# A change to a kernel

A Trainium2 kernel in Tile. Each change is traced through the code before it is run; then its result is given, and at the end why.

## The inputs

From the reference program:

~~~python
D_MODEL = 1024
BATCH = 1
SEQ = 1024
DEPTH = 1
GRID_W = 64
CTX_LEN = 256
MIX_WIDTH = D_MODEL
POOL_WIDTH = MIX_WIDTH // 2
N_POOL_GROUPS = 4
POOL_GROUP_DIM = POOL_WIDTH // N_POOL_GROUPS
POOL_WINDOWS = (2, 4, 8, 16)
ATTN_WIDTH = MIX_WIDTH - POOL_WIDTH
N_HEADS = 8
HEAD_DIM = ATTN_WIDTH // N_HEADS
NA_KH = 8
NA_KW = 16
NA_QB = 16
NA_KB = 32
NA_NCB = GRID_W // NA_QB
D_FF = 4 * D_MODEL
N_MOD = 6
EPS = 1e-6
kernel_name = 'hybrid_pool_natten_dit_block'
_drawn_inputs = setup_inputs
def setup_inputs(seed: int = 0) -> dict:
    key = jax.random.key(seed)
    ks = jax.random.split(key, 17)
    D = D_MODEL
    nrm = jax.random.normal
    return {
        'x': nrm(ks[0], (BATCH, SEQ, D), jnp.float32),
        'c': nrm(ks[1], (BATCH, D), jnp.float32),
        'ctx': nrm(ks[2], (BATCH, CTX_LEN, D), jnp.float32),
        'c_ctx': nrm(ks[3], (D,), jnp.float32),
        'w_mod': nrm(ks[4], (DEPTH, D, N_MOD * D), jnp.float32) * (0.5 * D ** -0.5),
        'b_mod': nrm(ks[5], (DEPTH, N_MOD * D), jnp.float32) * 0.02,
        'g_pre_mix': 1.0 + 0.1 * nrm(ks[6], (DEPTH, D), jnp.float32),
        'g_post_mix': 1.0 + 0.1 * nrm(ks[7], (DEPTH, D), jnp.float32),
        'g_pre_mlp': 1.0 + 0.1 * nrm(ks[8], (DEPTH, D), jnp.float32),
        'g_post_mlp': 1.0 + 0.1 * nrm(ks[9], (DEPTH, D), jnp.float32),
        'w_in': nrm(ks[10], (DEPTH, D, POOL_WIDTH + 3 * ATTN_WIDTH), jnp.float32) * D ** -0.5,
        'pool_w': nrm(ks[11], (DEPTH, N_POOL_GROUPS, POOL_GROUP_DIM, POOL_GROUP_DIM), jnp.float32) * POOL_GROUP_DIM ** -0.5,
        'pool_scale': 1.0 + 0.1 * nrm(ks[12], (DEPTH, POOL_WIDTH), jnp.float32),
        'rpb': 0.1 * nrm(ks[13], (DEPTH, N_HEADS, 2 * NA_KH - 1, 2 * NA_KW - 1), jnp.float32),
        'w_out': nrm(ks[14], (DEPTH, MIX_WIDTH, D), jnp.float32) * MIX_WIDTH ** -0.5,
        'w_mlp_in': nrm(ks[15], (DEPTH, D, D_FF), jnp.float32) * D ** -0.5,
        'w_mlp_out': nrm(ks[16], (DEPTH, D_FF, D), jnp.float32) * D_FF ** -0.5,
    }
def setup_inputs(seed=0):
    import zlib
    import numpy as np
    out = dict(_drawn_inputs(seed))
    spreads = {}
    factors = {'rpb': 8.0}
    for name, (base, spread) in spreads.items():
        noise = np.random.default_rng([zlib.crc32(name.encode()), seed]).standard_normal(out[name].shape)
        drawn = base * np.exp(spread * noise) if base else spread * noise
        out[name] = __import__('jax').numpy.asarray(drawn.astype(out[name].dtype))
    for name, factor in factors.items():
        out[name] = (out[name] * factor).astype(out[name].dtype)
    return out
~~~

## The kernel

This version passes the check below. Parts that the changes do not touch are left out, as marked.

~~~python
from contextlib import ExitStack, contextmanager
from itertools import chain, islice
import numpy as np
import concourse.bass as bass
import concourse.tile as tile
from concourse import mybir
from concourse.masks import make_identity
from concourse._compat import with_exitstack
F32 = mybir.dt.float32
F32R = mybir.dt.float32r
AF = mybir.ActivationFunctionType
ALU = mybir.AluOpType
PSUM = bass.MemoryType.PSUM
DRAM = bass.MemoryType.DRAM
P = 128
# ... lines 16 to 22 left out
HD = 64
# ... lines 24 to 29 left out
QR, QC = 16, 8
NM = GW // QC
NLOC = 3 * P
NKEY = NLOC + CTX
# ... lines 34 to 47 left out
def _edge_table():
    e = np.zeros((len(WINDOWS), 16), np.float32)
    for g, w in enumerate(WINDOWS):
# ... lines 51 to 64 left out
def hybrid_block(ctx, tc, x, ctx_in, w_mod, b_mod, gp1, gp2, w_in, pool_w, rpb, w_out, w1, w2, vectors,
# ... lines 66 to 76 left out
    def sm(name, n, bufs=1):
        return small.tile([P, n], F32, tag=name.split("_")[0], name=name, bufs=bufs)
# ... lines 79 to 81 left out
    def in_order(*engines):
# ... lines 83 to 85 left out
        yield last
# ... lines 87 to 94 left out
    tiles = lambda a: a.rearrange("(r m c) d -> m r c d", r=QR, m=NM)
    xg, og = tiles(x), tiles(out)
    ident = cst("ident", [P, P])
    make_identity(nc, ident)
# ... lines 99 to 103 left out
        nc.scalar.activation(junk, src, AF.Square, scale=D ** -0.5, accum_out=ms)
    def rsqrt_of(name, ms, more=None):
        v = sm(f"v{name}", 1, 4)
# ... lines 107 to 110 left out
        r = sm(f"r{name}", 1, 4)
        nc.gpsimd.tensor_tensor(r, v, nhalf, ALU.pow)
        return r
    def high_part(src, hi, factor=1.0):
        if factor == 1.0:
            nc.scalar.copy(hi, src)
        else:
            nc.scalar.activation(hi, src, AF.Copy, scale=factor)
    def low_part(src, hi, lo, factor=1.0):
# ... lines 120 to 123 left out
    def split(src, hi, lo, factor=1.0):
# ... lines 125 to 131 left out
    def step_split(src, hi, lo, factor=1.0):
# ... lines 133 to 147 left out
    def add_to(to, more):
        nc.gpsimd.dma_start(to, more, accum_op=add)
# ... lines 150 to 153 left out
    def three(ps, ahi, alo, bhi, blo, first, last, more=False):
# ... lines 155 to 157 left out
    def modulated(tmp, name, src, scale, shift, hi, lo, n, on_act=False, kept=None):
        h = tmp.tile([P, 512], F32, tag="t", name=f"{name}t", bufs=7)[:, :n] if kept is None else kept
        if on_act:
            nc.scalar.activation(h, src, AF.Identity, bias=shift, scale=scale)
            nc.scalar.copy(hi, h)
# ... lines 163 to 175 left out
    def mod_sum(name, c, alloc, sT):
        acc = mod_begin(name, c, alloc)
        yield acc
        for k in range(KT):
            mod_add(acc, mod_part(name, c, k), sT, k)
            yield acc
# ... lines 182 to 208 left out
    with tc.tile_pool(name="ps1", bufs=6, space=PSUM) as ps1, tc.tile_pool(name="tmp1", bufs=3) as tmp:
# ... lines 210 to 241 left out
        se = sm("se", 16)
# ... lines 243 to 249 left out
        def squares(name, t):
            jk = page(f"jk{name}")
            ms = sm(f"ms_{name}", 1, 4)
# ... lines 253 to 257 left out
        def spare(ps, n):
            for _ in range(n):
                nc.tensor.transpose(ps, ident, ident)
        def turned(pts, ns, ks):
            for k in ks:
                for n in ns:
                    nc.tensor.transpose(pts[k][:, (n % 4) * P : (n % 4 + 1) * P], xn[n][:, k * P : (k + 1) * P], ident)
        def by_bands(copy, h, ks):
            for k in ks:
                if xT[k] is None:
                    xT[k] = page(f"xT{k}")
                to = xT[k].rearrange("p (m r c) -> p m r c", m=NM, r=QR)[:, :, 8 * h : 8 * h + 8]
                copy(to, pts[h][k].rearrange("p (r m c) -> p m r c", m=NM, c=QC))
        on_act, on_dve = nc.scalar.copy, nc.vector.tensor_copy
# ... lines 272 to 312 left out
        def mod_kept(q, pm):
            mr = tmp.tile([P, 256], F32, tag="mrow", name=f"mrow{q}", bufs=2)
            nc.scalar.copy(mr, pm[:, :256])
# ... lines 316 to 321 left out
        def shift_scale(q, mr):
# ... lines 323 to 326 left out
            hs = slice(2 * q, 2 * q + 2)
            for v in range(2):
                nc.vector.tensor_tensor(a1[v][:, hs], pv[:, 1, v], b_sc[:, hs], add)
                nc.vector.tensor_tensor(a1[v][:, hs], a1[v][:, hs], g1c[:, hs], mul)
                if q < 2:
                    nc.vector.tensor_tensor(s1[v][:, hs], pv[:, 0, v], b_sh[:, hs], add)
                else:
                    nc.vector.scalar_tensor_tensor(s1[v][:, hs], pv[:, 0, v], -1.0, b_sh[:, hs], mul, sub)
# ... lines 335 to 344 left out
        def some_sums(b, js, k):
            h = hx[b][k]
            hi, lo = h[:, :512], h[:, 512:]
            for n, (low, r) in enumerate(((0, hi), (1, hi), (0, lo))):
# ... lines 349 to 351 left out
        def kept_sums(b, j):
            if up[j] is None:
                up[j] = page(f"u{j}")
            nc.scalar.copy(up[j].rearrange("p (r m c) -> p m r c", r=QR, m=NM)[:, 4 * b : 4 * b + 4],
# ... lines 356 to 368 left out
        nc.scalar.copy(wu0h, raw_u[0])
# ... lines 370 to 380 left out
        for q in range(4):
# ... lines 382 to 394 left out
            if q == 2:
                for i, t in enumerate(cp):
                    squares(f"c{i}", t)
                for i, t in enumerate(cp):
# ... lines 399 to 407 left out
        def stored_sum(name, place, a, b):
            stored[name] = dram.tile([P, 4, 512], F32, tag=f"tok{name}", name=f"tok{name}")
            for i, (to, ai, bi) in enumerate(zip(quarter(place), quarter(a), quarter(b))):
                nc.vector.tensor_tensor(to, ai, bi, add)
                nc.sync.dma_start(stored[name][:, i], to)
                yield
# ... lines 414 to 431 left out
        for _ in stored_sum("S1", "A22", "A21", "A22"):
            pass
# ... lines 434 to 436 left out
        for _ in stored_sum("S3", "A21", "A21", "A11"):
            pass
        combined_more("T1", "B11")
        sums = chain(stored_sum("S2", "A11", "A22", "A11"), stored_sum("S4", "A12", "A12", "A11"))
        for _ in islice(sums, 4):
            pass
# ... lines 443 to 446 left out
        for k in range(KT):
            for i in range(2):
                o = (k % 2) * 256 + i * P
                nc.tensor.transpose(pct[k // 2][:, o : o + P], cp[i][:, k * P : (k + 1) * P], ident)
# ... lines 451 to 462 left out
        for what, n in (("w", 0), ("c", 0), ("c", 1), ("s", 2), ("c", 2), ("c", 3), ("w", 1), ("c", 4), ("c", 5), ("w", 2),
# ... lines 464 to 469 left out
            else:
                for _ in islice(sums, n):
                    pass
        for j in (2, 3):
            kept_sums(1, j)
        for _ in sums:
            pass
        rest = []
        def background(n):
            for _ in range(n):
                while rest:
                    try:
                        next(rest[0])
# ... lines 483 to 486 left out
        kept_row = dram.tile([P, D], F32, tag="row", name="row")
        def mod_parts(name, c, n):
            accs[name] = mod_begin(name, c, page)
            yield
            for k in range(n):
# ... lines 492 to 494 left out
                yield
        def column_sums(name, acc, to, bank):
            nc.scalar.copy(acc[:, :256], mod_sums_of(name, acc, bank))
            mod_out(name, acc)
            nc.gpsimd.dma_start(to, gates[name].rearrange("o (k p) -> p (o k)", p=P))
# ... lines 500 to 545 left out
        def context_keys(j, ks):
            if j not in pkc:
                pkc[j] = bank(f"pkc{j}")
            for k in ks:
                hi, lo = (wk(wgt, k, n, j * P, P) for n in range(2))
                products = [(pkc[j][:, :512], hi, hc[k][2]), (pkc[j][:, :CTX], lo, hc[k][0])]
                for n, (ps, w, h) in enumerate(products if k < KT - 1 else products[::-1]):
                    nc.tensor.matmul(ps, w, h, start=(k == 0 and n == 0), stop=(k == KT - 1 and n == 1))
        def context_kept(j):
            nc.scalar.copy(kc[:, j], pkc[j][:, :CTX])
# ... lines 556 to 595 left out
        with tc.issue_after(last[ET.DVE]), tc.issue_after(last[ET.Activation]):
            for i in range(2):
                ps = bank(f"pvc{i}")
                token_group(ps, wgt, ctx_tok(i))
                nc.scalar.copy(vcp[:, i * 512 : (i + 1) * 512], ps)
# ... lines 601 to 614 left out
        def token_operand(name, raw):
            rows_of[name] = []
            for i in range(4):
# ... lines 618 to 620 left out
                yield
        order = ("B11", "B21", "T2", "T1", "B22")
        pairs = [(n, of) for n in order for of in "KQ"] + [("T3", "K"), ("T4", "K"), ("T3", "Q"), ("T4", "Q")]
        raws, weights = {}, {}
        def pair_load(i):
            n, of = pairs[i]
            raws[i] = load(f"w{of}{n}", combined[n, of] if (n, of) in combined else weight_block(n, of))
        def pair_split(i):
            n, of = pairs[i]
            scale = 1.0 if of == "K" else -HD ** -0.5
            weights[n, of] = high_low(f"w{of}{n}", raws.pop(i), scale if n == "B11" else -scale)
        rows = [("sc", 4, k) for k in range(4, KT)] + [("a", 2, k) for k in range(KT)]
        def row_load(i):
            raws[rows[i]] = mod_part(*rows[i])
        def row_sum(i):
            name, _, k = rows[i]
            if name not in accs:
                accs[name] = mod_begin(name, 2, page)
            mod_add(accs[name], raws.pop(rows[i]), sx, k)
        plan = ("ww", "wr", "wr", "wr", "r", "wr", "r", "wr", "r", "w", "", "wr", "", "wr", "r", "w", "r", "w", "", "w", "", "w")
        turns = {"w": iter([(pair_load, pair_split, i) for i in range(len(pairs))]),
                 "r": iter([(row_load, row_sum, i) for i in range(len(rows))])}
        ring = [next(turns[c]) for c in "".join(plan)]
        assert next(turns["r"], None) is None and next(turns["w"], None) is None
        loads, uses = iter(ring), iter(ring)
        def fetch(n=1):
            for get, _, i in islice(loads, n):
                get(i)
        def use(step):
            for _, put, i in islice(uses, len(plan[step + 1]) if step + 1 < len(plan) else 0):
                put(i)
                fetch()
        def seventh(ps, j, a, w, begin):
            hi, lo = w
            for k in range(4):
                o = k * 256 + j * P
                three(ps, hi[:, o : o + P], lo[:, o : o + P], *rows_of[a][k], begin and k == 0, k == 3, more=not begin)
        vp = [page(f"v{i}") for i in range(4)]
        sraw = {}
        for n, m in enumerate((4, 5, 6, 7, 0, 1, 2, 3)):
            ps = bank(f"pv{m}")
            token_group(ps, wgt, lat_tok(m // 4, m % 4))
            nc.scalar.copy(vp[m // 2][:, (m % 2) * 512 : (m % 2) * 512 + 512], ps)
            with in_order(ET.SP) as loaded:
                background(2 if n < 3 else 1 if n < 7 else 0)
            if 2 <= n < 6:
                difference_split(n - 2)
            if n == 1:
                with tc.issue_after(last[ET.SP]):
                    sraw["S2"] = token_raw("S2")
            if 3 <= n < 7:
                pool_out(n - 3)
            if n == 0:
                combined_more("T2", "T1")
            if n == 4:
                with tc.issue_after(loaded[ET.SP]):
                    combined_copy("T3", "B22")
                    combined_copy("T4", "B21")
            if n == 6:
                combined_more("T3", "B12")
                combined_more("T4", "T2")
            if n == 6:
                fetch(4)
                for _ in token_operand("S2", sraw["S2"]):
                    pass
                sraw["S1"] = token_raw("S1")
        vb = [vp[m // 2][:, (m % 2) * 512 : (m % 2) * 512 + 512] for m in range(NM)]
        tabs, msk = [], []
        def mask_page():
            mskp = page("msk")[:, : 2 * NLOC]
            nc.sync.dma_start(mskp, mask)
            msk.append(mskp.rearrange("p (a i r c) -> p a i r c", a=2, i=3, r=QR))
        def tables(j):
            if j < 2:
                tabs.append([page(f"tab{j}{e}") for e in range(2)])
                for t in tabs[j]:
                    nc.gpsimd.memset(t[:, NLOC:NKEY], 0.0)
            u = wraw.tile([P, 1024], F32, tag="raw", name="U0w") if j == 0 else page(f"U{j}")
            u = u.rearrange("p (e t) -> p e t", e=2)
            for e in range(2):
                base = rpb.offset + (2 * j + e) * TR * TC
                nc.sync.dma_start(u[:, e, :ULEN], bass.AP(tensor=rpb.tensor, offset=base,
                                                                 ap=[[TC, QR], [1, QC], [1, ULEN]]))
            for e in range(2):
                uv = u[:, e, : QR * TC].rearrange("p (r c) -> p r c", c=TC)
                t = tabs[j % 2][e]
                for a, o in ((1, 0), (0, NKEY)):
                    for i in range(3):
                        nc.gpsimd.tensor_tensor(
                            t[:, o + i * P : o + (i + 1) * P].rearrange("p (r c) -> p r c", c=QC),
                            msk[0][:, a, i], uv[:, :, i * QC : (i + 1) * QC], sub)
        kT, qT = [None] * 4, [[None] * 2 for _ in range(4)]
        by_tile = lambda t: t.rearrange("p (m t) -> p m t", t=P)
        query = lambda j, b: by_tile(qT[j][b])[:, :, ::-1]
        def result(of, j, b):
            if of == "K":
                if kT[j] is None:
                    kT[j] = page(f"kT{j}")
                return kT[j][:, b * 512 : (b + 1) * 512]
            if qT[j][b] is None:
                i = j - j % 2
                qp = page(f"q{b}_{i}")
                qT[i][b], qT[i + 1][b] = qp[:, :512], qp[:, 512:]
            return query(j, b)
        operand = {"P1": ("A11", "B11"), "P2": ("A12", "B21"), "P6": ("S2", "T2"), "P5": ("S1", "T1"), "P3": ("S4", "B22"),
                   "P7": ("S3", "T3"), "P4": ("A22", "T4")}
        def kept_product(name, of, j, src):
            out = lambda i, b: result(of, i + j, b)
            if of == "Q":
                src = by_tile(src)
            if name == "P1":
                nc.scalar.copy(out(0, 1), src)
            elif name == "P2":
                nc.scalar.copy(out(0, 0), src)
            elif name == "P6":
                nc.vector.tensor_tensor(out(0, 1), src, out(0, 1), add)
            elif name == "P5":
                nc.vector.tensor_tensor(out(2, 1), out(0, 1), src, sub)
            elif name == "P3":
                nc.vector.tensor_tensor(out(2, 0), src, out(0, 1), sub)
            elif name == "P7":
                nc.vector.tensor_tensor(out(2, 1), out(2, 1), src, sub)
            else:
                nc.vector.tensor_tensor(out(0, 1), src, out(0, 1), sub)
        def half_product(name, of, j, banks):
            a, w = operand[name]
            seventh(banks[j], j, a, weights[w, of], name not in ("P2", "P3", "P4"))
        products = [(n, of) for n in ("P1", "P2", "P6", "P5", "P3") for of in "KQ"] + [("P7", "K"), ("P4", "K")]
        pool_order.__exit__(None, None, None)
        with in_order(ET.PE, ET.Pool, ET.Activation, ET.DVE, ET.SP) as pooling:
            banks = {of: [bank(f"p{of}{j}") for j in range(2)] for of in "KQ"}
            use(-1)
            for step, (n, of, j) in enumerate([(n, of, j) for n, of in products for j in range(2)]):
                half_product(n, of, j, banks[of])
                use(step)
                if step in (5, 9, 17):
                    name = {5: "S1", 9: "S4", 17: "S3"}[step]
                    parts = token_operand(name, sraw[name])
                if step in (5, 7, 9, 11, 17, 19):
                    next(parts)
                    next(parts)
                if step in (7, 11):
                    name = {7: "S4", 11: "S3"}[step]
                    sraw[name] = token_raw(name)
                if step == 14:
                    mask_page()
                if step == 20:
                    tables(0)
                if step in (21, 22):
                    for g in range(2):
                        pool_mixed(2 * (step - 21) + g)
                kept_product(n, of, j, banks[of][j])
    with (
        tc.tile_pool(name="ps_s", bufs=2, space=PSUM) as ps_s,
        tc.tile_pool(name="ps_o", bufs=1, space=PSUM) as ps_o,
        tc.tile_pool(name="att", bufs=1) as att,
    ):
        bank = lasting
        units = [(j, m) for j in range(4) for m in range(NM)]
        probs, least, sums, shares, turns, turned, fifths, heads = {}, {}, {}, {}, {}, {}, {}, {}
        pa, pz = (ps_o.tile([P, 512], F32, tag=n, name=n) for n in ("pa", "pz"))
        sides = (pa[:, 256:448], pz[:, :192])
        def scores(i):
            j, m = units[i]
            inner = 0 < m < NM - 1
            n = NKEY if inner else 4 * P
            o = 1 if m == 0 else 0
            q = qT[j][m // 4]
            cols = slice((m % 4) * P, (m % 4 + 1) * P)
            heads = [slice(e * HD, (e + 1) * HD) for e in range(2)]
            S = [ps_s.tile([P, 1024], F32, tag="S", name=f"S{j}_{m}_{e}") for e in range(2)]
            if inner:
                parts = ((128, kT[j][:, (m - 1) * P : (m + 2) * P]), (512, kc[:, j, :]))
            else:
                parts = ((0, kc[:, j, :]), (256, kT[j][:, (m + o - 1) * P : (m + o + 1) * P]))
            for c0, keys in parts:
                for e, hs in enumerate(heads):
                    nc.tensor.matmul(S[e][:, c0 : c0 + keys.shape[1]], q[hs, cols], keys[hs], start=True, stop=True)
            halves = lambda a: a.rearrange("p (a b) -> p a b", a=2)
            for e in range(2):
                t = tabs[j % 2][e]
                sp = att.tile([P, NKEY], F32, tag="sp", name=f"sp{j}_{m}_{e}", bufs=6)[:, :n]
                if inner:
                    s, bt, to = S[e][:, 128:768], t[:, :NKEY], sp
                else:
                    s, to = halves(S[e][:, 0:512]), halves(sp)
                    if o:
                        bt = halves(t[:, 2 * P : 8 * P])[:, :, P:]
                    else:
                        bt = halves(t[:, NLOC : NLOC + 512])
                nm = sm(f"nm_{i}_{e}", 1, 6)
                nc.vector.tensor_tensor_reduce(out=to, in0=s, in1=bt, scale=1.0, scalar=BIG, op0=add, op1=ALU.min,
                                               accum_out=nm)
                probs[i, e] = sp
                least[i, e] = nm
        def exps(i, e):
            if e == 0:
                sums[i] = sm(f"su_{i}", 2, 4)
            sp = probs[i, e]
            nc.scalar.activation(sp, sp, AF.Exp, bias=least[i, e], scale=-1.0, accum_out=sums[i][:, e : e + 1])
        def share(i):
            ri = sm(f"ri_{i}", 2, 2)
            nc.vector.reciprocal(ri, sums[i])
            shares[i] = att.tile([P, P], F32, tag="ri", name=f"rb{i}", bufs=2)
            nc.vector.tensor_copy(shares[i].rearrange("p (e t) -> p e t", e=2),
                                  ri.rearrange("p (e o) -> p e o", o=1).to_broadcast([P, 2, HD]))
        def turn(i):
            inner = 0 < units[i][1] < NM - 1
            t = [bank(f"T{i}_{h}") for h in range(2)]
            turned[i] = t
            halves = [slice(h * HD, (h + 1) * HD) for h in range(2)]
            def both(to, src):
                for h, hs in enumerate(halves):
                    nc.tensor.transpose(to(h), src(hs), ident[hs, hs])
            both(lambda h: sides[h][:, :HD], lambda hs: shares[i][hs])
            for e in range(2 if inner else 0):
                both(lambda h: sides[h][:, (e + 1) * HD : (e + 2) * HD], lambda hs: probs[i, e][hs, 4 * P : 5 * P])
            for c in range(4):
                for e in range(2):
                    o = (4 * e + c) * HD
                    both(lambda h: t[h][:, o : o + HD], lambda hs: probs[i, e][hs, c * P : (c + 1) * P])
        def fifth_kept(i):
            n = (3 if 0 < units[i][1] < NM - 1 else 1) * HD
            fifths[i] = att.tile([P, 384], F32, tag="px", name=f"px{i}", bufs=4).rearrange("p (h t) -> p h t", h=2)
            for h in range(2):
                nc.scalar.copy(fifths[i][:, h, :n], sides[h][:, :n])
        def turn_kept(i, h, copy):
            if h == 0:
                turns[i] = page(f"pt{i}").rearrange("p (e i t) -> p e i t", e=2, i=4)
            copy(turns[i].rearrange("p e i t -> p (e i) t")[:, :, h * HD : (h + 1) * HD],
                 turned[i][h].rearrange("p (a t) -> p a t", a=8))
        def values(i):
            j, m = units[i]
            vc = [vcp[:, 0:512], vcp[:, 512:1024]]
            if 0 < m < NM - 1:
                vs = vb[m - 1 : m + 2] + vc
            else:
                o = 1 if m == 0 else 0
                vs = vc + vb[m + o - 1 : m + o + 1]
            cols = slice((i % 2) * P, (i % 2 + 1) * P)
            for c, v in enumerate(vs):
                for e in range(2):
                    f = (2 * j + e) * HD
                    nc.tensor.matmul(pa[e * HD : (e + 1) * HD, cols], v[:, f : f + HD],
                                     turns[i][:, e, c] if c < 4 else fifths[i][:, :, (e + 1) * HD : (e + 2) * HD],
                                     start=(c == 0), stop=(c == len(vs) - 1))
        def weighed(i):
            j, m = units[i]
            if m == 0:
                heads[j] = page(f"f{j}")
            to = heads[j].rearrange("p (m h t) -> p m h t", h=2, t=HD)[:, m, ::-1, ::-1]
            nc.vector.tensor_tensor(to, pa[:, (i % 2) * P : (i % 2 + 1) * P].rearrange("p (h t) -> p h t", h=2),
                                    fifths[i][:, :, :HD], mul)
        N = len(units)
        kks = (0, 1, 2, 3)
        raw_o, wo = {}, {}
        LOADS, HALVES = (8, 16, 26, 28), (12, 14, 20, 22, 32, 33, 33, 34)
        lows = []
        def high(src, hi, lo):
            nc.scalar.copy(hi, src)
            lows.append(lambda: nc.vector.tensor_tensor(lo, src, hi.bitcast(F32), sub))
        def low():
            while lows:
                lows.pop(0)()
        def mixed_split(j):
            mp = mix["A12"][j] = page(f"mix0_{4 + j}", F32R)
            high(heads[j][:, :512], mp[:, :512], mp[:, 512:])
        def weight_split(n):
            kk, cs = kks[n // 2], slice(n % 2 * 512, n % 2 * 512 + 512)
            if n % 2 == 0:
                wo[kk] = [whl.tile([P, 1024], F32R, tag="hl", name=f"wo0_{kk}{x}") for x in "hl"]
            hi, lo = wo[kk]
            high(raw_o[0, kk][:, cs], hi[:, cs], lo[:, cs])
        def weight_load(h, kk):
            raw_o[h, kk] = page(f"wor{h}_{kk}")
            nc.sync.dma_start(raw_o[h, kk].rearrange("p (a f) -> p a f", a=2), pair(w_out, kk, h * 512, 512))
        ssm = [sm(f"ssm{h}", NT) for h in range(2)]
        mp1 = {}
        def out_sums(ps, a, w, t, begin):
            for k in range(4):
                mp = mix[a][k]
                three(ps, mp[:, t * P : (t + 1) * P], mp[:, 512 + t * P : 512 + (t + 1) * P],
                      wk(w, k, 0, 0, 512), wk(w, k, 1, 0, 512), begin and k == 0, k == 3, more=not begin)
        def out_kept(h, t, ps, jk):
            hs = slice(h * 512, (h + 1) * 512)
            if t not in mp1:
                mp1[t] = page(f"mp1_{t}")
            mean_square(jk, ps, ssm[h][:, t : t + 1])
            nc.vector.tensor_tensor(mp1[t][:, hs], ps, G1[:, hs], mul)
        def out_operand(name, k, src):
            mp = mix[name][k] = page(f"{name}_{k}", F32R)
            split(src, mp[:, :512], mp[:, 512:])
        def halves_of(name):
            both = [page(f"{name}{i}") for i in range(2)]
            return [both[t // 2][:, (t % 2) * 512 : (t % 2) * 512 + 512] for t in range(4)]
        both = [page(f"ss{i}") for i in range(2)]
        sa2 = [both[k // 2][:, (k % 2) * 512 : (k % 2) * 512 + 512] for k in range(4)]
        s3, s1a = [p[:, :512] for p in pools], [p[:, 512:] for p in pools]
        def out_load(name, row, col, pool=None):
            raw = page(name) if pool is None else pool.tile([P, 1024], F32, tag="raw", name=name)
            nc.sync.dma_start(halved(raw), out_block(row, col))
            return raw
        halved = lambda t: t.rearrange("p (a f) -> p a f", a=2)
        out_block = lambda kk, col: pair(w_out, kk, col * 512, 512)
        first_pool = in_order(ET.Pool)
        first_pool.__enter__()
        last_queries = [bank(f"pqv{j}") for j in range(2)]
        with in_order(ET.PE, ET.Activation, ET.DVE, ET.SP) as projected:
            def last_query(n, j):
                half_product(n, "Q", j, last_queries)
                kept_product(n, "Q", j, last_queries[j])
            for j in range(2):
                last_query("P7", j)
            for i in range(N + 4):
                if i < N and units[i][1] == 2 and units[i][0] < 3:
                    tables(units[i][0] + 1)
                if i in LOADS:
                    weight_load(0, kks[LOADS.index(i)])
                if i == N:
                    t1 = [out_load(f"to1_{kk}w", kk, 1) for kk in (0, 1)]
                    b22 = [out_load(f"bo22_{kk}w", kk, 1) for kk in (2, 3)]
                    t3 = [out_load(f"to3_{kk}w", kk, 1) for kk in (2, 3)]
                    for to, kk in zip(t1, (0, 1)):
                        add_to(halved(to), out_block(kk, 0))
                if i == N - 2:
                    G1 = gate_page("a")
                if i > 3:
                    weighed(i - 4)
                    if i % 8 == 3:
                        j = i // 8 - 1
                        add_to(s1a[j], heads[j][:, 512:])
                        add_to(sa2[j], heads[j][:, 512:])
                rest_of_bank = lambda name: pz[:, 256:]
                if i == 0:
                    gain = mod_gain(gp1, att.tile([P, 256], F32, tag="gp", name="gpa"), nc.sync)
                if i == 4:
                    mod_gate("a", accs["a"], gain, rest_of_bank)
                    mod_out("a", accs["a"])
                    accs["sh"] = page("accsh2")
                    nc.sync.dma_start(accs["sh"], kept_row)
                if i == 5:
                    column_sums("sc", accs["sc"], scale2, rest_of_bank)
                if i == 8:
                    column_sums("sh", accs["sh"], s2, rest_of_bank)
                if i in (1, 2):
                    with tc.issue_after(pooling[ET.Pool]):
                        for k in (2 * i - 2, 2 * i - 1):
                            add_to(s3[k], s1a[k])
                if i in (5, 6):
                    for k in (2 * i - 10, 2 * i - 9):
                        nc.sync.dma_start(sa2[k], s3[k])
                if 8 < i < N and i % 8 == 7:
                    j = i // 8 - 1
                    add_to(heads[j][:, :512], sa2[j])
                low()
                if i > 0 and i % 8 == 0:
                    mixed_split(i // 8 - 1)
                for n, at in enumerate(HALVES):
                    if at == i:
                        weight_split(n)
                if i < N:
                    scores(i)
                else:
                    t = i - N
                    if t == 0:
                        x, s1 = [], halves_of("so1_")
                    if t % 2 == 0:
                        xs = ps_s.tile([P, 1024], F32, tag="S", name=f"pox{t}")
                        x += [xs[:, :512], xs[:, 512:]]
                    out_sums(x[t], "A11", wo, t, True)
                    nc.scalar.copy(s1[t], x[t])
                if 1 < i <= N + 1:
                    turn(i - 2)
                    fifth_kept(i - 2)
                if i < N:
                    exps(i, 0)
                if 1 < i <= N + 1:
                    turn_kept(i - 2, 0, nc.scalar.copy)
                if i < N:
                    exps(i, 1)
                if 1 < i <= N + 1:
                    turn_kept(i - 2, 1, nc.vector.tensor_copy)
                if i < 2:
                    last_query("P4", i)
                if 0 < i <= N:
                    share(i - 1)
                if 2 < i <= N + 2:
                    values(i - 3)
                if i > N:
                    out_operand("S1", i - N - 1, s1a[i - N - 1])
            low()
            for t in range(4):
                out_sums(x[t], "A12", [wo[2], wo[3]], t, False)
            t2 = [out_load(f"to2_{kk}w", kk, 1, wraw) for kk in (2, 3)]
            t4 = [out_load(f"to4_{kk}w", kk, 0, wraw) for kk in (2, 3)]
            for i in range(2):
                add_to(t2[i], t1[i])
            add_to(heads[3][:, :512], sa2[3])
            for i in range(2):
                add_to(halved(t3[i]), out_block(i, 1))
            for i in range(2):
                add_to(t4[i], t2[i])
            first_pool.__exit__(None, None, None)
            wt1 = [high_low(f"to1_{t}", t1[t]) for t in range(2)]
            junk = lambda t: att.tile([P, NKEY], F32, tag="sp", name=f"jo0_{t}", bufs=6)[:, :512]
            out_operand("S2", 0, sa2[0])
            out_kept(0, 0, x[0], junk(0))
            out_operand("S2", 1, sa2[1])
            out_operand("S1", 3, s1a[3])
            out_kept(0, 1, x[1], junk(1))
            out_operand("S2", 2, sa2[2])
            out_operand("S2", 3, sa2[3])
            for t in (2, 3):
                out_kept(0, t, x[t], junk(t))
    with tc.tile_pool(name="ps2", bufs=6, space=PSUM) as ps2:
      def bank(name):
          if name[:3] == "phv" or name in ("poz_0", "poz_1") or name[:2] in ("px", "py") and name[-2:] in ("_3", "_7"):
              return lasting(name)
          return ps2.tile([P, 512], F32, tag="mm", name=name)
      with ExitStack() as tmp2:
        tmp = tmp2.enter_context(tc.tile_pool(name="tmp2", bufs=4))
        out_weights = lambda name, raw: [high_low(f"{name}_{i}", r) for i, r in enumerate(raw)]
        def out_junk(h, t):
            return tmp.tile([P, 512], F32, tag="t", name=f"jo{h}_{t}")
        def out_less(h, t, a, b):
            c = tmp.tile([P, 512], F32, tag="z", name=f"co{h}_{t}", bufs=7)
            nc.vector.tensor_tensor(c, a, b, sub)
            return c
        def out_square(h, t, c):
            mean_square(out_junk(h, t), c, ssm[h][:, t : t + 1])
        def out_gated(h, t, c):
            if t not in mp1:
                mp1[t] = page(f"mp1_{t}")
            hs = slice(h * 512, (h + 1) * 512)
            nc.vector.tensor_tensor(mp1[t][:, hs], c, G1[:, hs], mul)
        def out_bank_sums(name, a, w):
            ps = [bank(f"{name}_{t}") for t in range(4)]
            for t in range(4):
                out_sums(ps[t], a, w, t, True)
            return ps
        x1d = [dram.tile([P, D], F32, tag=f"x1_{t}", name=f"x1_{t}") for t in range(NT)]
        rows, root = {}, {}
        def row_load(t):
            rows[t] = page(f"xr{t}")
            nc.sync.dma_start(rows[t], xg[t])
        def row_root(t):
            root[t] = rsqrt_of(f"m_{t}", ssm[0][:, t : t + 1], ssm[1][:, t : t + 1])
        def row_added(t):
            xt = rows[t]
            nc.vector.scalar_tensor_tensor(xt, mp1[t], root[t], xt, mul, add)
            nc.gpsimd.dma_start(x1d[t], xt)
            if t < 4:
                row_squared(t)
        def row_squared(t):
            root[t] = sm(f"sx_{t}", 1, 4)
            mean_square(mp1[t], rows[t], root[t])
        def row_second(t):
            root[t] = rsqrt_of(f"n_{t}", root[t])
        def row_scaled(t):
            nc.vector.tensor_scalar_mul(mp1[t], rows[t], root[t])
        first_order = in_order(ET.PE)
        first = first_order.__enter__()
        s5, u2 = halves_of("so5_"), s1
        with tc.issue_after(projected[ET.DVE]), tc.issue_after(projected[ET.Activation]), in_order(ET.Activation, ET.DVE) as added:
            z = out_bank_sums("poz", "S1", wt1)
            wt2 = out_weights("to2", t2)
            y = out_bank_sums("poy", "S2", wt2)
            for k in range(4):
                out_operand("S4", k, heads[k][:, :512])
                if k == 1:
                    nc.scalar.copy(s5[0], z[0])
            for k in range(4):
                out_operand("S3", k, s3[k])
                if k < 3:
                    nc.scalar.copy(s5[k + 1], z[k + 1])
# ... lines 1096 to 1133 left out
        less_a2, less_s2 = sm("na2", 8), sm("ns2", 8)
# ... lines 1135 to 1140 left out
        def transposed(b, kp):
            pts = []
            for o in range(2):
                k = 2 * kp + o
                pt = bank(f"px{b}_{k}")
                for i in range(4):
                    nc.tensor.transpose(pt[:, i * P : (i + 1) * P], mp1[4 * b + i][:, k * P : (k + 1) * P], ident)
                pts.append(pt)
            return pts
        def normal_pair(b, kp, pts, both=True):
            f = page(f"nf{b}_{kp}")
            a, d = (less_a2, less_s2) if b == (kp < 2) else (a2, s2)
            for o, pt in enumerate(pts):
                k = 2 * kp + o
                fo = f[:, o * 512 : (o + 1) * 512]
                if b and o and both:
# ... lines 1157 to 1195 left out
        def row_steps():
            yield
            gate_steps(1, 7)
            gate_steps(0, 4)
            yield
            row_root(4)
            gate_steps(0, 5)
            yield
            row_added(4)
            row_root(5)
            yield
# ... lines 1207 to 1209 left out
            yield
# ... lines 1211 to 1214 left out
            yield
# ... lines 1216 to 1219 left out
            yield
# ... lines 1221 to 1223 left out
            yield
            row_second(6)
            row_squared(7)
            yield
            row_scaled(6)
            row_second(7)
            yield
            row_scaled(7)
            yield
# ... lines 1233 to 1235 left out
        def second_steps(b12, b22):
# ... lines 1237 to 1244 left out
            for kp in range(2):
                combined(kp)
                yield
            for name in ("T2", "T1", "T3", "B22", "T4"):
                for kp in range(2):
                    token_part(name, kp, source[name][kp])
                    yield
        NF = DFF // P
        NPAIR = NF // 2
        EARLY, SPILLED = 10, 6
# ... lines 1255 to 1259 left out
        def weight_parts(p, which):
# ... lines 1261 to 1271 left out
            for n in which:
# ... lines 1273 to 1283 left out
                yield w
# ... lines 1285 to 1308 left out
        def early_sequence():
            for p in range(0, EARLY, 2):
                both = [weight_parts(q, ("A11", "A12")) for q in (p, p + 1) if q < EARLY]
                for _ in range(2):
                    for g in both:
                        yield next(g)
        def sequence():
            for p in range(NPAIR):
                yield from weight_parts(p, ("S2", "S1", "S3", "S4", "A22") if p < EARLY else
# ... lines 1318 to 1325 left out
        def first_kept(p, x):
# ... lines 1327 to 1331 left out
            nc.scalar.copy(s1, x)
# ... lines 1333 to 1368 left out
        def block_pair(p, ahead, final=False):
# ... lines 1370 to 1385 left out
            nc.scalar.copy(c22, z)
# ... lines 1387 to 1442 left out
        def operands(name, g, made=None):
# ... lines 1444 to 1480 left out
        with tc.issue_after(added[ET.DVE]), tc.issue_after(added[ET.Activation]), in_order(ET.Activation, ET.DVE) as first_part:
# ... lines 1482 to 1484 left out
            for p in range(0, EARLY, 2):
                for sum in (1, 2):
                    for q in (p, p + 1):
# ... lines 1488 to 1495 left out
                        next(between, None)
# ... lines 1497 to 1512 left out
        assert next(row_b, None) is None
        first_order.__exit__(None, None, None)
        fixed.append(True)
        with tc.issue_after(first[ET.PE]), in_order(ET.PE, ET.Activation, ET.DVE, ET.SP):
# ... lines 1517 to 1521 left out
            def halves(name):
                both = [page(f"{name}{i}") for i in range(2)]
                return [both[t // 2][:, (t % 2) * 512 : (t % 2) * 512 + 512] for t in range(4)]
# ... lines 1525 to 1536 left out
            sq = [sm(f"sy{h}", NT) for h in range(2)]
# ... lines 1538 to 1570 left out
            s1 = halves("s1")
            for t in range(4):
                nc.scalar.copy(s1[t], x[t])
            y = four("pyy")
            for g in range(NG):
# ... lines 1576 to 1578 left out
                if g == NG - 1:
                    u2 = halves("u2")
# ... lines 1581 to 1594 left out
            s5 = halves("s5")
            for t in range(4):
                nc.scalar.copy(s5[t], z[t])
# ... lines 1598 to 1647 left out
~~~

## The check

Each version is built for the chip and then run in the instruction-level simulator with its race detector on. The run must end, and the outputs must be finite and agree with the reference within bounds. A version can fail by a data race, a semaphore race, a deadlock, NaN or inf, wrong values, a read of memory that it has not written, or a refusal by the build. The simulator fills memory that was never written with NaN and refuses most reads of bytes that still belong to an earlier tile. Tile gives a tile its slot at its first write; tiles of one tag take their slots in the order in which the code first writes them, while other ready work may be reordered; a deadlock over slots is found when the kernel is built.

## Change 1, to the kernel above

~~~diff
--- before.py
+++ after.py
@@ -779,7 +779,7 @@
         units = [(j, m) for j in range(4) for m in range(NM)]
         probs, least, sums, shares, turns, turned, fifths, heads = {}, {}, {}, {}, {}, {}, {}, {}
         pa, pz = (ps_o.tile([P, 512], F32, tag=n, name=n) for n in ("pa", "pz"))
-        sides = (pa[:, 256:448], pz[:, :192])
+        sides = pz[:, :384].rearrange("p (h t) -> p h t", h=2)
         def scores(i):
             j, m = units[i]
             inner = 0 < m < NM - 1
@@ -829,21 +829,18 @@
             t = [bank(f"T{i}_{h}") for h in range(2)]
             turned[i] = t
             halves = [slice(h * HD, (h + 1) * HD) for h in range(2)]
-            def both(to, src):
-                for h, hs in enumerate(halves):
-                    nc.tensor.transpose(to(h), src(hs), ident[hs, hs])
-            both(lambda h: sides[h][:, :HD], lambda hs: shares[i][hs])
-            for e in range(2 if inner else 0):
-                both(lambda h: sides[h][:, (e + 1) * HD : (e + 2) * HD], lambda hs: probs[i, e][hs, 4 * P : 5 * P])
-            for c in range(4):
-                for e in range(2):
-                    o = (4 * e + c) * HD
-                    both(lambda h: t[h][:, o : o + HD], lambda hs: probs[i, e][hs, c * P : (c + 1) * P])
+            side = [shares[i]] + [probs[i, e][:, 4 * P : 5 * P] for e in range(2 if inner else 0)]
+            side = [(lambda h, n=n: sides[:, h, n * HD : (n + 1) * HD], src) for n, src in enumerate(side)]
+            main = [(lambda h, o=(4 * e + c) * HD: t[h][:, o : o + HD], probs[i, e][:, c * P : (c + 1) * P])
+                    for c in range(4) for e in range(2)]
+            for steps in zip(side + main, main + side):
+                for h, (to, src) in enumerate(steps):
+                    hs = halves[h]
+                    nc.tensor.transpose(to(h), src[hs], ident[hs, hs])
         def fifth_kept(i):
             n = (3 if 0 < units[i][1] < NM - 1 else 1) * HD
             fifths[i] = att.tile([P, 384], F32, tag="px", name=f"px{i}", bufs=4).rearrange("p (h t) -> p h t", h=2)
-            for h in range(2):
-                nc.scalar.copy(fifths[i][:, h, :n], sides[h][:, :n])
+            nc.scalar.copy(fifths[i][:, :, :n], sides[:, :, :n])
         def turn_kept(i, h, copy):
             if h == 0:
                 turns[i] = page(f"pt{i}").rearrange("p (e i t) -> p e i t", e=2, i=4)
@@ -950,7 +947,7 @@
                         j = i // 8 - 1
                         add_to(s1a[j], heads[j][:, 512:])
                         add_to(sa2[j], heads[j][:, 512:])
-                rest_of_bank = lambda name: pz[:, 256:]
+                rest_of_bank = lambda name: pa[:, 256:]
                 if i == 0:
                     gain = mod_gain(gp1, att.tile([P, 256], F32, tag="gp", name="gpa"), nc.sync)
                 if i == 4:
~~~

### Trace

1. The diff, hunk by hunk.
- Hunk 1: `sides` moves from two banks (`pa[:, 256:448]`, `pz[:, :192]`) to one: `pz[:, :384]` viewed as `[P, 2, 192]`.
- Hunk 2: `turn` issues the same transposes, h=0 in the order `side + main` and h=1 in the order `main + side`, interleaved. It touches `pz`, `t[0]`, `t[1]`, `shares`, `probs` and `ident`.
- Hunk 3: `fifth_kept` makes one ScalarE copy of `sides[:, :, :n]` instead of two.
- Hunk 4: `rest_of_bank` moves from `pz[:, 256:]` to `pa[:, 256:]`, used by `mod_gate` and `column_sums`.

2. Layout after the change. `pa` and `pz` are each `[128, 512]` fp32, one 2 KiB bank.
- `pz`: h=0 takes columns 0:192, h=1 takes 192:384.
- `pa`: columns 0:256 hold the `values` sums (`cols` = `(i % 2) * P`), and 256:512 is now `rest_of_bank`.
- No columns overlap, and no allocation changes.

3. Row tiles. With `hs = halves[h]`, h=0 reads `src[0:64]` with `ident[0:64, 0:64]`, and h=1 reads `src[64:128]` with `ident[64:128, 64:128]`. The Trainium skill, TensorE: Matmul & The Clock Gate, states that the row position of a tile comes from the start partition of the SBUF operands. So h=0 is row tile 0 and h=1 is row tile 64. Each output is `[128 partitions, 64 columns]` and covers all four quadrants of its bank. Before the change each row tile had its own banks: h=0 wrote `pa` and `t[0]`, h=1 wrote `pz` and `t[1]`. Now both row tiles write `pz`.

4. Data of the transposes. Do the same bytes get the same values?
- `side[n]` writes `sides[:, h, n*64:(n+1)*64]`, with `n=n` bound as a default: n=0 from `shares[i]`, n=1 and n=2 from `probs[i, e][:, 512:640]`. `src[hs]` then takes the partition half, as before.
- `main` binds `o=(4*e+c)*HD` as a default, and `src` is evaluated at once.
- Both lists hold 11 entries (inner) or 9 (edge), so `zip` drops nothing.
The values equal the old ones.

5. Issue order on TensorE, inner unit (i=3, `turn(1)`, m=1). S0..S2 are side entries, M0..M7 main entries. Each step is h0 then h1.
- step 0: S0→pz, M0→t1
- step 1: S1→pz, M1→t1
- step 2: S2→pz, M2→t1
- steps 3 to 7: M0..M4→t0, M3..M7→t1
- step 8: M5→t0, S0→pz
- step 9: M6→t0, S1→pz
- step 10: M7→t0, S2→pz

The last h0 write to `pz` is instruction 5 of 22 and the first h1 write to `pz` is instruction 18. Twelve transposes lie between them. For an edge unit (i=2, `turn(0)`, m=0, and the last, `turn(31)`, m=7), h0 writes `pz` as instruction 1 and h1 as instruction 18 of 18. No step puts both row tiles into `pz` side by side.

6. Does distance order the two writes? The Trainium skill, PSUM — Partial Sum Buffer, says that different row tiles cannot access one bank at the same time, that software must synchronise them, and that two such writes into one bank × quadrant raise the collision error or give wrong sums. It also says that matmuls start and complete in program order. That is an order of starts and an order of ends. It does not say that an earlier matmul has ended when a later one on another row tile starts, and row tiles run concurrently by design.

7. What stands between instruction 5 (h0, `pz`) and instruction 18 (h1, `pz`)?
- Tile gives two TensorE instructions queue order only, which suffices except across row tiles. Its protection there is a separate PSUM tile for each row tile, and this change gives that up.
- No other engine touches `pz` between the two. `fifth_kept(i - 2)` follows the whole of `turn(i - 2)`.
- Waits on inputs do not help. `shares[i]` is already awaited by instruction 1, and `probs[i, e]` was finished by `exps` two trips earlier. None of these waits depends on a transpose of this turn completing.
- The intervening M0 on h0 (instruction 7) follows S2 on the same row tile, and later h1 instructions follow it in the queue. On the chip, twelve transposes very likely outlast the drain of instruction 5. That is timing. No semaphore or drain makes the h1 write wait for the h0 write.

The pair is left without a synchronising edge in every `turn`, first at `turn(0)`. The Trainium skill does not say whether a run of intervening matmuls counts as a separation.

8. Across turns. The h1 write at the end of `turn(i)` and the h0 write at the start of `turn(i+1)` both hit `pz`. Between them `nc.scalar.copy(fifths[i][:, :, :n], sides[:, :, :n])` reads both halves. It waits for the h1 write, and S0 of the next turn overwrites columns 0:64 that it reads, so S0 waits for the copy. This pair is ordered through ScalarE.

9. The merged copy. For n=192 source and destination are `[128, 2, 192]`. For n=64 the source is columns 0:64 and 192:256, exactly what S0 wrote for h0 and h1. Offset 192×4 = 768 B is aligned, and ScalarE may read PSUM. Readers: `weighed` takes `fifths[i][:, :, :HD]`, and `values` takes columns 64:192 only when c=4, which happens for inner units alone (5 entries in `vs`). No unwritten byte is read.

10. `rest_of_bank` in `pa` and the written-bits. Can a `start=True` matmul into `pa[:, 256:]` clear the bits of an open `values` group? A group runs c=0..4 within one `values` call. Its e=0 and e=1 halves sit on partitions 0:64 and 64:128, in different quadrants. At i=4, 5 and 8, `mod_gate` and `column_sums` are written before `values(i - 3)` and after `values(i - 4)` of the previous trip. `in_order(ET.PE, ...)` encloses the loop, so they fall between groups. The reverse case: a `values` start would clear the bits of a `mod_sums_of` group only if interleaved, and the same order excludes that. The bodies of `in_order`, `mod_gate` and `mod_sums_of` are left out.

11. Other engines on `pa`. `nc.scalar.copy(acc[:, :256], ...)` now reads `pa`, beside the VectorE read in `weighed` and the TensorE writes in `values`. Tile serialises same-bank pairs of different engines within one tensor. The width is 256 columns as before. `values` operands start at partition 0 with 128 rows, so they are full-row matmuls. The h0 row-tile writes have left `pa`, so this hunk adds no half-row writer to it.

12. Weighing. Values, shapes, reads and written-bits close in steps 4, 8, 9, 10 and 11. One fault stays open: `sides[:, 0, ...]` and `sides[:, 1, ...]` in the single bank `pz` are written by row tiles 0 and 64 with queue order alone between them, in all 32 turns. The reordering keeps them 12 to 16 instructions apart, which leaves room for a pass if intervening same-row-tile matmuls are counted as ordering. The printed lines show no wait, so the forecast is a PSUM bank conflict between two TensorE writes, met first in `turn(0)`.

Verdict before the run: it fails with a data race (chance of passing: 36 in 100).

### Result

The version failed with a data race.

~~~text
PsumBankConflict: PSUM bank conflict (core 0): PE WRITE(pz_2075) and the earlier PE WRITE(pz_2075) both use PSUM bank 7, partitions 0-31, and nothing orders them: the earlier instruction is PE instruction #1067 and engine PE is only synchronized with PE instructions through #1062. PSUM collision: two Tensor Engine matmuls from different row tiles (stationary operands at SBUF partitions 0 and 64, tiling mode 64x128) write the same PSUM bank quadrant (partitions 0-127 and 0-127) without ordering. The PE array runs different row tiles of one tiling mode concurrently; on trn2 this is NRT error 1004 (PSUM_COLLISION) at 4 or more fp32 columns per matmul and silently wrong sums at 1-2 columns.
Prior Instruction I-2210 :  PE Matmult wait:S[DVE_49]>=273 out=[dt.float32@pz_2075_set:[[512, 128], [1, 64]]] in=[dt.float32@ident_72_set:[[128, 64], [1, 64]], dt.float32@rb0_2173_set:[[128, 64], [1, 128]]] start_tensor_calc=True stop_tensor_calc=True is_transpose=True tile_size=(64, 128) tile_position=(0, 0) 
Current Instruction I-2227 :  PE Matmult out=[dt.float32@pz_2075_set+192:[[512, 128], [1, 64]]] in=[dt.float32@ident_72_set+8256:[[128, 64], [1, 64]], dt.float32@rb0_2173_set+8192:[[128, 64], [1, 128]]] start_tensor_calc=True stop_tensor_calc=True is_transpose=True tile_size=(64, 128) tile_position=(64, 0)  update:S[PE_49]+=2
~~~

## Trying a fix

Steps 6, 7 and 12 found it: I-2210 (row 0) and I-2227 (row 64, `pz_2075_set+192`) are the two halves of `turn(0)`'s transpose of `shares[0]`, with nothing ordering them in bank 7. One full-row transpose per side source removes the second row tile.

~~~diff
--- before.py
+++ after.py
@@ -780,5 +780,5 @@
         probs, least, sums, shares, turns, turned, fifths, heads = {}, {}, {}, {}, {}, {}, {}, {}
         pa, pz = (ps_o.tile([P, 512], F32, tag=n, name=n) for n in ("pa", "pz"))
-        sides = pz[:, :384].rearrange("p (h t) -> p h t", h=2)
+        sides = pz[:, :384]
         def scores(i):
             j, m = units[i]
@@ -831,15 +831,15 @@
             halves = [slice(h * HD, (h + 1) * HD) for h in range(2)]
             side = [shares[i]] + [probs[i, e][:, 4 * P : 5 * P] for e in range(2 if inner else 0)]
-            side = [(lambda h, n=n: sides[:, h, n * HD : (n + 1) * HD], src) for n, src in enumerate(side)]
+            for n, src in enumerate(side):
+                nc.tensor.transpose(sides[:, n * P : (n + 1) * P], src, ident)
             main = [(lambda h, o=(4 * e + c) * HD: t[h][:, o : o + HD], probs[i, e][:, c * P : (c + 1) * P])
                     for c in range(4) for e in range(2)]
-            for steps in zip(side + main, main + side):
-                for h, (to, src) in enumerate(steps):
-                    hs = halves[h]
+            for to, src in main:
+                for h, hs in enumerate(halves):
                     nc.tensor.transpose(to(h), src[hs], ident[hs, hs])
         def fifth_kept(i):
-            n = (3 if 0 < units[i][1] < NM - 1 else 1) * HD
-            fifths[i] = att.tile([P, 384], F32, tag="px", name=f"px{i}", bufs=4).rearrange("p (h t) -> p h t", h=2)
-            nc.scalar.copy(fifths[i][:, :, :n], sides[:, :, :n])
+            n = (3 if 0 < units[i][1] < NM - 1 else 1) * P
+            fifths[i] = att.tile([P, 384], F32, tag="px", name=f"px{i}", bufs=4)
+            nc.scalar.copy(fifths[i][:, :n], sides[:, :n])
         def turn_kept(i, h, copy):
             if h == 0:
@@ -860,5 +860,5 @@
                     f = (2 * j + e) * HD
                     nc.tensor.matmul(pa[e * HD : (e + 1) * HD, cols], v[:, f : f + HD],
-                                     turns[i][:, e, c] if c < 4 else fifths[i][:, :, (e + 1) * HD : (e + 2) * HD],
+                                     turns[i][:, e, c] if c < 4 else fifths[i][:, (e + 1) * P : (e + 2) * P],
                                      start=(c == 0), stop=(c == len(vs) - 1))
         def weighed(i):
@@ -868,5 +868,5 @@
             to = heads[j].rearrange("p (m h t) -> p m h t", h=2, t=HD)[:, m, ::-1, ::-1]
             nc.vector.tensor_tensor(to, pa[:, (i % 2) * P : (i % 2 + 1) * P].rearrange("p (h t) -> p h t", h=2),
-                                    fifths[i][:, :, :HD], mul)
+                                    fifths[i][:, :P].rearrange("p (h t) -> p h t", h=2), mul)
         N = len(units)
         kks = (0, 1, 2, 3)
~~~

All printed writes to `pz` now use all 128 rows, so no pair of row tiles meets there; the `main` halves keep separate banks. The side columns become source, half, token, and both readers of `fifths` follow, with one copy kept. No tile grows: 3 × 128 = 384 columns. The remaining risk is `rest_of_bank` in `pa`, whose matmuls sit in left-out `mod_sums_of` and `mod_gate`; they are likely full-row too, so a pass is expected. Chance of passing: 85 in 100.

The patched version passed the check.

The pass confirms that full-row side transposes into `pz` meet no conflict; no chip ran this version. It cures the fault: one row tile remains there. `sides` in one bank, the single copy and `rest_of_bank` in `pa` stay. The `zip` order, which paired a side half on one row tile with a main half on the other, is given up. The forecast guessed at `mod_sums_of` and `mod_gate`, which are left out; no run tested that hunk alone.

## Why change 1 failed

The rule, from the message and from the Trainium skill, PSUM — Partial Sum Buffer: writes from different row tiles of one tiling mode into one bank and quadrant must be synchronised by software. Before the change separate banks protected these lines: h=0 wrote `pa` and `t[0]`, h=1 wrote `pz` and `t[1]`.

The collision is real on trn2. Whether two writes with 16 transposes between them would overlap on a chip was not run.

The trace in hindsight. Steps 3 and 7 decided it, and step 5's count for an edge unit holds: the message names the first and the last transpose of `turn(0)`.

The result settles the doubt of steps 7 and 12: the checker does not count intervening transposes as ordering, not even 16. "Very likely outlast the drain" in step 7 stays a guess about the chip. The failing run stopped in `turn(0)`, so the inner-unit pair and the claim for all 32 turns were not run.

Steps 10 and 11 rested on the left-out bodies of `in_order`, `mod_gate` and `mod_sums_of`. The patched version keeps `rest_of_bank` in `pa` and passed, which agrees with both steps in the simulator.

To carry over. When a change merges PSUM destinations into one tile, list the SBUF start partition of the operands of every matmul or transpose that writes it. Writers from different row tiles of one tiling mode may not write the same bank and quadrant without ordering: separate banks, a wait or an explicit drain between them, or one full-row instruction as here each cure it; disjoint columns or distance in the PE queue do not order them.
